# A change to a kernel

A Trainium2 kernel in raw Bass. Each change is traced through the code before it is run; then its result is given, and at the end why.

## The inputs

From the reference program:

~~~python
D_MODEL = 1024
BATCH = 1
SEQ = 256
DEPTH = 2
MEM_LEN = 256
MIX_WIDTH = D_MODEL
HG_WIDTH = MIX_WIDTH // 2
HG_HEADS = 4
HG_DK = HG_WIDTH // HG_HEADS
HG_DV = HG_WIDTH // HG_HEADS
HG_CHUNK = 64
ATT_WIDTH = MIX_WIDTH - HG_WIDTH
ATT_HEADS = 8
ATT_DH = ATT_WIDTH // ATT_HEADS
DILATED_PATTERNS = ((128, 1), (512, 4), (2048, 16))
ROPE_THETA = 10000.0
X_HEADS = 4
X_DH = D_MODEL // X_HEADS
N_GROUPS = 4
EXPERTS_PER_GROUP = 4
N_EXPERTS = N_GROUPS * EXPERTS_PER_GROUP
TOP_K_IN_GROUP = 2
EXPERT_FF = 512
NORM_EPS = 1e-6
IN_PROJ_WIDTH = 4 * HG_WIDTH + 3 * ATT_WIDTH
IN_SPLITS = (HG_WIDTH, 2 * HG_WIDTH, 3 * HG_WIDTH, 4 * HG_WIDTH,
             4 * HG_WIDTH + ATT_WIDTH, 4 * HG_WIDTH + 2 * ATT_WIDTH)
kernel_name = 'hybrid_hgrn2_dilated_attn_hmoe'
F32 = jnp.float32
_drawn_inputs = setup_inputs
def setup_inputs(seed: int = 0) -> dict:
    key = jax.random.key(seed)
    ks = jax.random.split(key, 24)
    def w(k, shape, fan_in):
        return jax.random.normal(k, shape, F32) * (fan_in ** -0.5)
    def gain(k, shape):
        return 1.0 + 0.02 * jax.random.normal(k, shape, F32)
    return {
        'x': jax.random.normal(ks[0], (BATCH, SEQ, D_MODEL), F32),
        'mem': jax.random.normal(ks[1], (BATCH, MEM_LEN, D_MODEL), F32),
        'positions': (jnp.arange(SEQ, dtype=jnp.int32)[None, :]
                      + jax.random.randint(ks[2], (BATCH, 1), 0, 4096, dtype=jnp.int32)),
        'norm_mix': gain(ks[3], (DEPTH, D_MODEL)),
        'w_in': w(ks[4], (DEPTH, D_MODEL, IN_PROJ_WIDTH), D_MODEL),
        'hg_lower_bounds': 1.0 + 0.1 * jax.random.normal(ks[5], (DEPTH, HG_WIDTH), F32),
        'hg_out_norm': gain(ks[6], (DEPTH, HG_WIDTH)),
        'w_out': w(ks[7], (DEPTH, MIX_WIDTH, D_MODEL), MIX_WIDTH),
        'norm_cross': gain(ks[8], (DEPTH, D_MODEL)),
        'norm_mem': gain(ks[9], (DEPTH, D_MODEL)),
        'wq_x': w(ks[10], (DEPTH, D_MODEL, D_MODEL), D_MODEL),
        'wkv_x': w(ks[11], (DEPTH, D_MODEL, 2 * D_MODEL), D_MODEL),
        'wo_x': w(ks[12], (DEPTH, D_MODEL, D_MODEL), D_MODEL),
        'norm_ffn': gain(ks[13], (DEPTH, D_MODEL)),
        'w_router_group': w(ks[14], (DEPTH, D_MODEL, N_GROUPS), D_MODEL),
        'w_router_expert': w(ks[15], (DEPTH, D_MODEL, N_EXPERTS), D_MODEL),
        'w_gate': w(ks[16], (DEPTH, N_EXPERTS, D_MODEL, EXPERT_FF), D_MODEL),
        'w_up': w(ks[17], (DEPTH, N_EXPERTS, D_MODEL, EXPERT_FF), D_MODEL),
        'w_down': w(ks[18], (DEPTH, N_EXPERTS, EXPERT_FF, D_MODEL), EXPERT_FF),
        'norm_final': gain(ks[19], (D_MODEL,)),
    }
def setup_inputs(seed=0):
    import zlib
    import numpy as np
    out = dict(_drawn_inputs(seed))
    spreads = {}
    factors = {'norm_cross': 4.041, 'norm_mem': 3.051, 'norm_final': 2.844}
    for name, (base, spread) in spreads.items():
        noise = np.random.default_rng([zlib.crc32(name.encode()), seed]).standard_normal(out[name].shape)
        drawn = base * np.exp(spread * noise) if base else spread * noise
        out[name] = __import__('jax').numpy.asarray(drawn.astype(out[name].dtype))
    for name, factor in factors.items():
        out[name] = (out[name] * factor).astype(out[name].dtype)
    return out
~~~

## The kernel

This version passes the check below. Parts that the changes do not touch are left out, as marked.

~~~python
import math
from contextlib import ExitStack
import numpy as np
import concourse.bass as bass
from concourse import mybir
P = 128
ALU = mybir.AluOpType
ACT = mybir.ActivationFunctionType
F32 = mybir.dt.float32
I32 = mybir.dt.int32
BF16 = mybir.dt.bfloat16
AX = mybir.AxisListType.X
D = 1024
C = D // P
T = 256
M = T // P
DEPTH = 2
# ... lines 18 to 43 left out
def job_list():
# ... lines 45 to 48 left out
    for j, some in enumerate(BETWEEN):
        jobs += some + [(f"lev{j}_{m}", "D") for m in range(M)]
# ... lines 51 to 65 left out
NAMES = [n for n, _ in JOBS]
NJ = len(JOBS)
EMPTIER = dict(JOBS)
NTH = {n: sum(w == EMPTIER[n] for _, w in JOBS[:i + 1]) for i, (n, _) in enumerate(JOBS)}
EMPTIED = {w: sum(x == w for _, x in JOBS) for w in "AD"}
# ... lines 71 to 74 left out
    bank_of, before, free, begun = {}, {}, [(i % 8, None) for i in range(1, 9)], set()
# ... lines 76 to 95 left out
def unit_places():
# ... lines 97 to 107 left out
    for layer, key, slot in order:
# ... lines 109 to 113 left out
        places[layer, key] = slot, sum(k not in ALL_SUMS for _, k in had) + 1, had[-1] if had else None
        had.append((layer, key))
    return places
PLACES = unit_places()
# ... lines 118 to 150 left out
    def __init__(self, eng, sem, base=0):
        self.eng, self.sem, self.base, self.n = eng, sem, base, 0
    def link(self, ins):
        self.n += 1
        ins.then_inc(self.sem, 1)
        self.eng.wait_ge(self.sem, self.base + self.n)
def trunk(nc, x_in, mem_in, pos_in, inv_in, gains_in, og_in, w_mix, w_router, w_experts, nf_in, out):
    ctx = ExitStack()
    with ctx:
        def sb(name, shape, dt=F32):
            return ctx.enter_context(nc.sbuf_tensor(name, shape, dt))
        def sem(name):
            return ctx.enter_context(nc.semaphore(name))
# ... lines 164 to 166 left out
        hT = sb("hT", [P, C, T])
        keys = sb("keys", [P, 2, C, T])
        memT, KT = keys[:, 0, :, :], keys[:, 1, :, :]
# ... lines 170 to 172 left out
        both = sb("both", [P, 4 * W + M * D])
        rot = both[:, 0:4 * W]
        av = late[:, 3 * M * W:].rearrange("p (m n) -> p m n", m=M)
        work = sb("work", [P, 4, HG_HEADS * T])
        S = late[:, 2 * M * W:3 * M * W].rearrange("p (m a t) -> p m a t", m=M, a=HG_HEADS)
# ... lines 178 to 185 left out
        ident = sb("ident", [P, P])
        columns = sb("columns", [P, P], BF16)
        gains = sb("gains", [P, DEPTH, 40])
# ... lines 189 to 195 left out
        before = sb("before", [P, P], BF16)
# ... lines 197 to 202 left out
        E = work[:, :, :].rearrange("p a b -> p (a b)")
        attT = xs[:, :, :].rearrange("p a (g t) -> p (a g) t", t=T)
        QxT = rot[:, :].rearrange("p (n t) -> p n t", t=T)
        Px = work[:, 0:2, :].rearrange("p m (h s) -> p m h s", s=T)
# ... lines 207 to 218 left out
        mrs = sm[:, 86:88]
# ... lines 220 to 223 left out
        banks = [ctx.enter_context(nc.psum_tensor(f"bank{i}", [P, W], F32)) for i in range(8)]
        loaded = [[sem(f"loaded{s}_{half}") for half in range(2)] for s in range(SLOTS + 4)]
        last_loaded = [[sem(f"last_loaded{s}_{c}") for c in range(4 if s < 4 else 5)] for s in range(2, 6)]
        kv_loaded, kv_done, kv_emptied = sem("kv_loaded"), sem("kv_done"), sem("kv_emptied")
        router_loaded = sem("router_loaded")
        late_reset = sem("late_reset")
        x_loaded, gains_loaded, angles_loaded = sem("x_loaded"), sem("gains_loaded"), sem("angles_loaded")
        mem_loaded = [sem(f"mem_loaded{m}") for m in range(M)]
        mem_gained = sem("mem_gained")
        og_loaded, nf_loaded = sem("og_loaded"), sem("nf_loaded")
# ... lines 234 to 240 stand in the diff
        gains_done = sem("gains_done")
        job_done = sem("job_done")
        empt = {"A": sem("emptied_by_scalar"), "D": sem("emptied_by_vector")}
        sq_done = sem("sq_done")
# ... lines 245 to 293 left out
        r_loaded = [[sem(f"r_loaded{l}_{q}") for q in range(2)] for l in range(DEPTH)]
# ... lines 295 to 303 left out
        def slot_view(slot):
            if slot < SLOTS:
                return ring[:, slot, :]
            return {LATE: late[:, :], KEYS: keys[:, :, :, :].rearrange("p a c t -> p (a c t)"), WORK: E, SPARE: both[:, :]}[slot]
        def unit(name, L=0):
            return slot_view(PLACES[L, name][0]).rearrange("p (c n) -> p c n", c=C)
        def wait_loaded(eng, L, key, half):
            slot, nth, _ = PLACES[L, key]
            eng.wait_ge(loaded[slot][half], 16 * nth)
        def wait_free(eng, L, key, half=1):
            slot, _, had = PLACES[L, key]
# ... lines 315 to 322 left out
            elif old in UNITS[:KV_UNITS]:
                eng.wait_ge(kv_done, 2 * UNITS.index(old) + 2)
            else:
                wait_job(eng, l, LAST_USE[old])
        def later(view, j):
            h = 1 << (j - 1)
            return view.rearrange("p (b u i) -> p b u i", u=2, i=h)[:, :, 1, :]
# ... lines 330 to 335 stand in the diff
        tots = []
        off = 0
        for j in range(1, 7):
            tots.append(TOT[:, :, off:off + (T >> j)])
            off += T >> j
# ... lines 341 to 379 left out
        rowsT = [hT[:, :, 0:P], hT[:, :, P:T]]
# ... lines 381 to 402 left out
        def either_way(eng, L, routed, dense, routed_first=None, routed_last=None, dense_first=None, dense_last=None):
            eng.wait_ge(flag_done, L + 1)
            fullest = eng.value_load(most[0:1, 0:1], min_val=0, max_val=T)
# ... lines 406 to 421 left out
        def _(sp):
            for m in range(M):
                sp.dma_start(E[:, m * D:(m + 1) * D], mem_in[m * P:(m + 1) * P, :]).then_inc(mem_loaded[m], 16)
            def load_half(slot, src, half):
                n = C * W // 2
                sp.dma_start(slot_view(slot)[:, half * n:(half + 1) * n], src[:, half * n:(half + 1) * n]).then_inc(loaded[slot][half], 16)
            def load(slot, src):
                for half in range(2):
                    load_half(slot, src, half)
            for L in range(DEPTH):
# ... lines 432 to 441 left out
                for i, key in enumerate(EXPERT_UNITS):
                    slot, _, had = PLACES[L, key]
# ... lines 444 to 471 left out
        def _(pe):
# ... lines 473 to 475 left out
            def open_bank(L, name):
                if BANK_BEFORE[name]:
                    wait_emptied(pe, L, BANK_BEFORE[name])
                else:
                    pe.wait_ge(kv_emptied, BANK[name] + 1 if L == 0 else 8 * L + (8 if BANK[name] == 0 else LOOP_KV))
# ... lines 481 to 483 left out
            def transposes(L, name, src, rows=P):
                b = open_bank(L, name)
                for k, s in enumerate(src):
                    last = nc.tensor.transpose(b[:, k * P:(k + 1) * P], s, ident[:, :])
                close(last)
            def by_columns(src, m, c2):
                return [src[:, m, (4 * c2 + k) * P:(4 * c2 + k + 1) * P] for k in range(4)]
            def project(L, name, lhs, m, w):
                b = open_bank(L, name)
                for c in range(C):
                    last = nc.tensor.matmul(b[:, :], lhs[:, c, m * P:(m + 1) * P], w[:, c, :], start=(c == 0), stop=(c == C - 1))
                close(last)
            def halves_of(k, steps):
                lo, hi = 2 * steps[0] - k * C, 2 * steps[-1] + 2 - k * C
                return range(max(lo, 0), max(min(hi, C), 0))
            def kv_job(j, b, w, memory, chunks=range(C), parts=None):
                for k in range(2 if j < 4 else 1):
                    for c in halves_of(k, chunks) if j < 4 else chunks:
# ... lines 502 to 505 left out
                        if j < 4:
                            n = (2 * (j % 2) + k) * P
                            last = nc.tensor.matmul(b[:, k * T:(k + 1) * T], w[:, c, n:n + P], memory[:, c, :], start=(c == 0), stop=(c == C - 1))
                        else:
                            last = nc.tensor.matmul(b[:, :], memory[:, c, (j % 2) * P:(j % 2 + 1) * P], w[:, c, :], start=(c == 0), stop=(c == C - 1))
                if chunks[-1] == C - 1:
                    last.then_inc(kv_done, 1)
            def next_kv(j, b, chunks=range(C)):
# ... lines 514 to 524 stand in the diff
                        last = nc.tensor.transpose(b[:, k * P:(k + 1) * P], s, ident[:, :])
                    last.then_inc(mem_tr, 1)
            pe.wait_ge(mem_gained, 3)
# ... lines 528 to 535 stand in the diff
                        kv_job(7, banks[0], kv_unit, memT, chunks)
                    else:
# ... lines 538 to 543 stand in the diff
                for m in range(M):
                    pe.wait_ge(normed, 6 * L + m + 1)
                    for c2 in range(2):
                        transposes(L, f"t1_{m}{c2}", by_columns(xs, m, c2))
                        if (m, c2) == (0, 1):
                            last_values(range(5, 6))
                        elif (m, c2) == (1, 1 if L else 0):
                            last_values(range(6, C))
# ... lines 552 to 597 left out
                for name, _ in FIRST_SEVENTHS:
                    seventh(name)
                for j, some in enumerate(BETWEEN):
                    for name, _ in some:
# ... lines 602 to 608 left out
                    if j == TOP:
                        pe.wait_ge(q_done, 16 * L + 2 * j)
                        pe.wait_ge(k_done, 14 * L + 2 * (j - 1))
                        tops = [open_bank(L, f"lev{j}_{m}") for m in range(M)]
# ... lines 613 to 619 left out
                    for m in range(M):
# ... lines 621 to 624 left out
                        b = open_bank(L, f"lev{j}_{m}")
# ... lines 626 to 641 left out
                for a in range(HG_HEADS):
                    last = nc.tensor.matmul(b[:, a * P:(a + 1) * P], K[:, a, 0:P], Q[:, a, P:T], start=True, stop=True)
# ... lines 644 to 670 left out
                def shares_T(k):
                    pe.wait_ge(shares_done, 6 * L + (2, 2, 4, 4, 6, 6)[k])
                    if k < 2:
                        src = [E[:, (4 * k + i) * P:(4 * k + i + 1) * P] for i in range(4)]
                    else:
                        jb, h0 = k % 2, 4 * (k // 4)
                        src = [E[:, D + (h0 + i) * T + jb * P:D + (h0 + i) * T + (jb + 1) * P] for i in range(4)]
                    transposes(L, f"et{k}", src)
                def values(g):
                    b = open_bank(L, f"ap{g}")
                    for c in range(2):
                        for u in range(2):
                            h = 4 * g + 2 * c + u
                            nc.tensor.matmul(b[DH * u:DH * (u + 1), c * T:(c + 1) * T], av[:, 0, h * DH:(h + 1) * DH],
                                             PT0[:, h, :, :].rearrange("p m t -> p (m t)"), start=True, stop=False)
                        for u in range(2):
                            h = 4 * g + 2 * c + u
                            last = nc.tensor.matmul(b[DH * u:DH * (u + 1), c * T + P:(c + 1) * T], av[:, 1, h * DH:(h + 1) * DH],
# ... lines 689 to 691 left out
                def rows_out(name, n, m, chunks):
                    w = unit(f"{name[0]}{n}", L)
                    for c in chunks:
                        last = nc.tensor.matmul(held[name[1:], n, m][:, :], hT[:, c, m * P:(m + 1) * P], w[:, c, :], start=(c == 0), stop=(c == C - 1))
# ... lines 696 to 720 left out
                for i, (n, m) in enumerate(outputs):
                    if i == 0:
# ... lines 723 to 725 left out
                        close(rows_out("owo", n, m, range(6, C)))
                    else:
                        close(rows_out("owo", n, m, range(4, C)))
# ... lines 729 to 754 left out
                def memory_scores(g, m, ready):
                    wait_emptied(pe, L, ready)
                    b = open_bank(L, f"sx{g}{m}")
                    for i in range(2):
                        h = 2 * g + i
                        for k in range(2):
                            last = nc.tensor.matmul(b[:, i * T:(i + 1) * T], QxT[:, 2 * h + k, m * P:(m + 1) * P],
                                                    KT[:, 2 * h + k, :], start=(k == 0), stop=(k == 1))
# ... lines 763 to 767 left out
                def memory_values(g):
                    wait_emptied(pe, L, f"pt{g}1")
                    for h in (2 * g, 2 * g + 1):
                        b = open_bank(L, f"px{h}")
                        for half in range(2):
                            n = h * T + half * P
# ... lines 774 to 842 left out
                def router_kv(i, chunks=range(C)):
# ... lines 844 to 854 left out
                def keep_busy():
                    if L + 1 == DEPTH:
                        wait_emptied(pe, L, BANK_BEFORE["router_kv0"])
                        nc.tensor.matmul(banks[BANK["router_kv0"]][:, :], ident[:, :], hT[:, 0:2, :], start=True, stop=True)
# ... lines 859 to 870 left out
                router_kv(0, range(6, C))
# ... lines 872 to 882 left out
                def gate_up(p):
                    for g in range(2):
                        for c in range(C):
                            if g == 0 and c % 4 == 0:
                                pe.wait_ge(r_rowsT[L], 2 * p + 1 + c // 4)
                            for b2 in range(2):
# ... lines 889 to 891 left out
                                last = nc.tensor.matmul(banks[2 + g][b2 * CAP:(b2 + 1) * CAP, :], rows_T_of(p)[:, c, b2 * CAP:(b2 + 1) * CAP],
                                                        w, start=(c == 0), stop=(c == C - 1))
                            if p == 0 and g == 0 and c == C // 2 - 1:
# ... lines 895 to 897 left out
                fullest = pe.value_load(most[0:1, 0:1], min_val=0, max_val=T)
# ... lines 899 to 902 left out
                if L + 1 < DEPTH:
                    pe.wait_ge(kv_emptied, 8 + ROUTER_KV)
                gate_up(0)
                def rows_transposes(p, c2):
                    if c2 == 0:
                        pe.wait_ge(r_loaded[L][p % 2], 16 * ((p + 1) // 2))
                        if L + 1 < DEPTH:
                            pe.wait_ge(kv_emptied, 8 + min(p - 2 + ROUTER_KV, LOOP_KV - 1) + 1 if p > 1 else 8 + ROUTER_KV)
                    for k in range(4):
                        last = nc.tensor.transpose(banks[c2][:, k * P:(k + 1) * P], rows_of[L][:, p % 2, (4 * c2 + k) * P:(4 * c2 + k + 1) * P], ident[:, :])
# ... lines 913 to 926 left out
                def turned(p):
# ... lines 928 to 935 left out
                    for half in range(2):
                        pe.wait_ge(r_act[L], 2 * p + 1 + half)
                        for k in range(2):
                            at = (2 * half + k) * P
                            last = nc.tensor.transpose(banks[ACT_BANK[half]][:, k * P:(k + 1) * P], ract_of[L][:, at:at + P], ident[:, :])
# ... lines 941 to 946 left out
                    for m in range(M):
                        last = nc.tensor.transpose(banks[7][:, m * P:(m + 1) * P], gated[:, m, :], ident[:, :])
# ... lines 949 to 976 left out
                def dense(p):
                    n4 = 4 * p + 4
                    for b2 in range(2):
                        for s in (b2, 2 + b2):
                            fill(p, s)
                            w = expert_unit(p, s).rearrange("p (c n) -> p c n", c=C)
                            for m in range(M):
                                if s < 2:
                                    pe.wait_ge(d_act[L], n4 + 2 * b2)
                                for c in range(C):
                                    last = nc.tensor.matmul(banks[(0 if s < 2 else 2) + m][:, :], hT[:, c, m * P:(m + 1) * P],
                                                            w[:, c, :], start=(c == 0), stop=(c == C - 1))
                                last.then_inc(d_jobs[L], 1)
                        for m in range(M):
                            pe.wait_ge(d_act[L], n4 + 2 * b2 + m + 1)
                            pe.wait_ge(d_actT[L], n4 + 2 * b2 + m)
                            for k in range(4):
                                last = nc.tensor.transpose(banks[4][:, k * P:(k + 1) * P], actb[:, m, k * P:(k + 1) * P], ident[:, :])
# ... lines 995 to 1012 left out
                with pe.Else():
                    if L + 1 < DEPTH:
                        pe.wait_ge(kv_emptied, 8 + ROUTER_KV)
# ... lines 1016 to 1024 left out
        def _(act):
            for l in range(DEPTH):
                act.sem_inc(d_actT[l], 4)
            act.dma_start(gains[:, :, 0:36], gains_in).then_inc(gains_loaded, 16)
            act.wait_ge(zeroed, 1)
            nc.scalar.activation(sm[:, 108:109], sm[:, 109:110], ACT.Square)
            for m in range(M):
                act.wait_ge(mem_loaded[m], 16)
                nc.scalar.activation(sq, E[:, m * D:(m + 1) * D], ACT.Square, accum_out=mss[:, m:m + 1]).then_inc(mem_sq, 1)
                act.wait_ge(mem_sq, m + 1)
            for m in range(M):
                for c2 in range(2):
                    act.wait_ge(mem_gained, 2 * m + c2 + 1)
                    nc.scalar.activation(memT[:, 4 * c2:4 * c2 + 4, m * P:(m + 1) * P],
                                         banks[4 + 2 * m + c2][:, :].rearrange("p (c t) -> p c t", c=4), ACT.Copy).then_inc(mem_kept, 1)
# ... lines 1040 to 1043 left out
            nc.scalar.activation(gains[:, :, 36:40], gains[:, :, 36:40], ACT.Exp).then_inc(lb_exp, 1)
            act.wait_ge(zeroed, 2)
            act.dma_start(by_slot.rearrange("(g p) d -> p g d", p=P), S[:, :, :, :].rearrange("p m a t -> p (m a t)").unsqueeze(1).to_broadcast([P, PAIRS, D]))\
# ... lines 1047 to 1065 left out
            for L in range(DEPTH):
                act.wait_ge(y_done, 2 * L)
                with nc.allow_non_contiguous_dma(reason="one row to all partitions"):
                    act.dma_start(og[:, :], og_in[L:L + 1, :].rearrange("l n -> (l n)").partition_broadcast(P)).then_inc(og_loaded, 16)
                def empty(name, dst, func=ACT.Copy, scale=1.0, view=None):
                    wait_job(act, L, name)
                    src = bank(name)[:, :] if view is None else view
                    nc.scalar.activation(dst, src, func, scale=scale).then_inc(empt["A"], 1)
# ... lines 1074 to 1085 stand in the diff
                    empty_kv(L + 1, j, b)
                    if j % 2 and j < 7:
                        load_kv((j + 1) // 2)
                if L == 0:
                    act.wait_ge(x_loaded, 16)
# ... lines 1091 to 1098 left out
                for name, m in (("h_3", 0), ("h_7", 1)):
                    wait_emptied(act, L, name)
                    part = F[:, :, m * P:(m + 1) * P]
                    nc.scalar.activation(part, part, ACT.Exp, scale=-1.0).then_inc(f_exp, 1)
                empty("h_4", Q[:, :, P:T], view=q_found("h_4"))
                wait_job(act, L, "m1")
                nc.scalar.activation(hi[:, 1, :], bank("m1")[:, :], ACT.Copy)
                empty("m1", hi[:, 0, :])
                for m in range(M):
                    wait_job(act, L, f"hg{m}")
                    nc.scalar.activation(gg[:, m, :], bank(f"hg{m}")[:, :], ACT.Exp, scale=-1.0).then_inc(gate_exp, 1)
                for w, name in enumerate(("qT", "kT")):
                    for m in range(M):
                        empty(f"{name}{m}", attT[:, 4 * w:4 * w + 4, m * P:(m + 1) * P], scale=(DH ** -0.5 if w == 0 else 1.0),
# ... lines 1113 to 1118 left out
                act.dma_start(og[:, 0:C * (N_GROUPS + N_EXPERTS)], w_router[L, :, :]).then_inc(router_loaded, 16)
                at = 0
                for k, (m, heads) in enumerate(SCORES):
                    act.wait_ge(max_done, 6 * L + k + 1)
                    n = (m + 1) * P
                    for h in heads:
                        e = E[:, m * D + h * n:m * D + (h + 1) * n]
# ... lines 1126 to 1140 left out
                for k, (g, m) in enumerate(SX_ORDER):
# ... lines 1142 to 1144 left out
                    for i in range(2):
                        h = 2 * g + i
                        last = nc.scalar.activation(Px[:, m, h, :], bank(f"sx{g}{m}")[:, i * T:(i + 1) * T], ACT.Exp,
                                                    bias=xmx[:, m, h:h + 1], scale=X_DH ** -0.5, accum_out=xden[:, m, h:h + 1])
# ... lines 1149 to 1153 left out
                for m in range(M):
                    last = nc.scalar.activation(lexp[:, m, :], pad8[:, m, 0:N_GROUPS], ACT.Exp, bias=ngmx[:, m:m + 1],
                                                scale=rstd[:, m:m + 1], accum_out=gsum[:, m:m + 1])
                last.then_inc(lexp_done, 1)
                act.wait_ge(lmax_done, 2 * L + 2)
                for m in range(M):
                    last = nc.scalar.activation(e2[:, m:m + 1], e2[:, m:m + 1], ACT.Exp, scale=rstd[:, m:m + 1])
# ... lines 1161 to 1166 left out
                def units_read(p, name):
                    act.wait_ge(r_jobs[L], ROUTED[L][p, name])
                    act.sem_inc(slots_read, 1)
                def routed(p):
                    if p == 0:
                        units_read(p, "half")
                        if L + 1 == DEPTH:
                            act.wait_ge(r_jobs[L], ROUTED[L][p, "gate"])
                            nc.scalar.activation(rexp_of[L], banks[2][:, :], ACT.Exp, scale=-1.0).then_inc(r_gexp[L], 1)
# ... lines 1176 to 1178 left out
                    if p or L + 1 < DEPTH:
                        nc.scalar.activation(rexp_of[L], banks[2][:, :], ACT.Exp, scale=-1.0).then_inc(r_gexp[L], 1)
# ... lines 1181 to 1183 left out
                    for half in range(2):
                        act.wait_ge(r_jobs[L], ROUTED[L][p, f"act{half}"])
                        nc.scalar.activation(ractT_of[L][:, 2 * half:2 * half + 2, :], banks[ACT_BANK[half]][:, 0:2 * P].rearrange("p (c t) -> p c t", c=2),
                                             ACT.Copy).then_inc(r_evac[L], 1)
                    act.wait_ge(r_jobs[L], ROUTED[L][p, "weights"])
                    weights = banks[7][:, 0:M * P].rearrange("p (m t) -> p m t", m=M)
                    if in_parts(L, p):
                        nc.scalar.activation(gatedT, weights, ACT.Copy, accum_out=gate_of_slot).then_inc(r_evac[L], 1)
                    else:
                        nc.scalar.activation(gatedT, weights, ACT.Copy).then_inc(r_evac[L], 1)
                    if p + 3 < PAIRS:
                        load_rows(p + 3)
                    for n in range(2):
                        act.wait_ge(r_jobs[L], ROUTED[L][p, f"down{n}"])
                        if in_parts(L, p):
                            act.wait_ge(r_evac[L], EVACUATIONS * p + 3)
                            nc.scalar.activation(y_high[:, n * W:(n + 1) * W], banks[5 + n][:, :], ACT.Copy, scale=gate_of_slot).then_inc(r_evac[L], 1)
                        else:
                            nc.scalar.activation(yrows[:, n * W:(n + 1) * W], banks[5 + n][:, :], ACT.Copy).then_inc(r_evac[L], 1)
                    act.sem_inc(slots_read, 1)
                    if in_parts(L, p):
                        for n in range(2):
                            act.wait_ge(r_rest[L], 4 * p + 2 * n + 1)
                            nc.scalar.activation(y_mid[:, n * W:(n + 1) * W], y_rest, ACT.Copy).then_inc(r_mid[L], 1)
                    if L + 1 < DEPTH and ROUTER_KV + p < LOOP_KV:
                        next_kv(ROUTER_KV + p, banks[0])
                def dense(p):
                    n4 = 4 * p + 4
                    for b2 in range(2):
                        for m in range(M):
                            act.wait_ge(d_jobs[L], DENSE_JOBS * p + 10 * b2 + m + 1)
                            act.wait_ge(d_act[L], n4 + 2 * b2)
                            nc.scalar.activation(gexp[:, m, :], banks[m][:, :], ACT.Exp, scale=minus_rstd[:, m:m + 1]).then_inc(d_gexp[L], 1)
                        for m in range(M):
                            act.wait_ge(d_jobs[L], DENSE_JOBS * p + 10 * b2 + 4 + 3 * m + 1)
                            nc.scalar.activation(actT[:, :, :], banks[4][:, :].rearrange("p (c t) -> p c t", c=4), ACT.Copy)\
# ... lines 1220 to 1232 left out
        def _(pool):
# ... lines 1234 to 1244 left out
            nc.gpsimd.memset(ident[:, :], 0.0).then_inc(ident_done, 1)
            pool.wait_ge(ident_done, 1)
            nc.gpsimd.affine_select(out=ident[:, :], in_=ident[:, :], compare_op=ALU.not_equal, fill=1.0, base=0,
                                    pattern=[[-1, P]], channel_multiplier=1).then_inc(ident_done, 1)
# ... lines 1249 to 1252 left out
            def root(dst, src, n, width):
                link(nc.gpsimd.tensor_scalar(dst, src, 1.0 / n, EPS, ALU.mult, ALU.add))
                return nc.gpsimd.tensor_tensor(dst, dst, expo[:, 0:width], ALU.pow)
            for m in range(M):
                pool.wait_ge(mem_sq, m + 1)
                root(mrs[:, m:m + 1], mss[:, m:m + 1], D, 1).then_inc(mem_rstd, 1)
# ... lines 1259 to 1265 stand in the diff
                    for m in range(M):
                        pool.wait_ge(sq_done, 6 * L + 2 * k + m + 1)
                        if L and k == 0:
                            add_halves(m)
# ... lines 1270 to 1272 left out
                def h_weights(i, dst, one, two):
                    minus(dst, one, two, ALU.subtract).then_inc(h_weight_sum, 1)
# ... lines 1275 to 1286 left out
                if L:
                    pool.wait_ge(kv_done, 8 * L + 8)
# ... lines 1289 to 1313 left out
                for j in range(7):
                    h = 1 << j
                    tj = [F] + tots
                    for m in range(M):
                        kv = K[:, :, m * P:(m + 1) * P].rearrange("p a (b u i) -> p a b u i", u=2, i=h)[:, :, :, 0, :]
                        tv = tj[j][:, :, m * (P // h):(m + 1) * (P // h)].rearrange("p a (b u) -> p a b u", u=2)[:, :, :, 1]
                        wait_job(pool, L, f"lev{j + 1}_{m}")
                        nc.gpsimd.tensor_tensor(kv, kv, tv.unsqueeze(3).to_broadcast([P, HG_HEADS, P // (2 * h), h]), ALU.mult)\
# ... lines 1322 to 1332 left out
                fullest = pool.value_load(most[0:1, 0:1], min_val=0, max_val=T)
# ... lines 1334 to 1345 left out
        def _(dve):
            chain = Chain(dve, dve_chain)
            link = chain.link
            V = nc.vector
            for l in range(DEPTH):
# ... lines 1351 to 1360 stand in the diff
                    dve.wait_ge(mem_tr, 2 * m + c2 + 1)
                    V.tensor_tensor(hT[:, 4 * c2:4 * c2 + 4, m * P:(m + 1) * P],
# ... lines 1363 to 1368 stand in the diff
            link(V.tensor_tensor(mx, lb[0], lb[1], ALU.max))
            V.tensor_tensor(ex[0], lb[0], mx, ALU.subtract)
            V.tensor_tensor(ex[1], lb[1], mx, ALU.subtract).then_inc(lb_max, 1)
            dve.wait_ge(angles_loaded, 32)
            link(V.tensor_copy(posf, early[:, 0:M].bitcast(I32)))
# ... lines 1374 to 1384 left out
            for table, shift in ((red, 0.25), (ang, 0.0)):
                link(V.tensor_scalar(turns, ang, 1.0 / two_pi, shift, ALU.mult, ALU.add))
                link(V.tensor_scalar(turns, turns, MAGIC, None, ALU.add))
                link(V.tensor_scalar(turns, turns, MAGIC, None, ALU.subtract))
                link(V.scalar_tensor_tensor(table, turns, -c1, ang, ALU.mult, ALU.add))
                link(V.scalar_tensor_tensor(table, turns, -c2, table, ALU.mult, ALU.add))
                link(V.scalar_tensor_tensor(table, turns, -c3, table, ALU.mult, ALU.add))
                if shift:
# ... lines 1393 to 1398 stand in the diff
            tmp = PT[:, 2, 0, :].bitcast(I32)
            ge, le, m4, m16 = (PT[:, 2, k, :] for k in range(1, 5))
            V.tensor_scalar(ge, dif, float(P), None, ALU.is_ge)
            V.tensor_scalar(le, dif, float(P), None, ALU.is_le)
            link(V.tensor_scalar(tmp, dif, 3, None, ALU.bitwise_and))
# ... lines 1404 to 1432 left out
            link(V.tensor_tensor(lb[1], ex[0], ex[1], ALU.add))
            V.tensor_tensor(lb[0], ex[0], ex[0], ALU.subtract)
            link(V.tensor_tensor(lb[1], lb[1], ex[0], ALU.subtract))
            for l in range(DEPTH):
                last = V.tensor_scalar(ex[l], lb[l], -1.0, 1.0, ALU.mult, ALU.add)
# ... lines 1438 to 1443 stand in the diff
            for L in range(DEPTH):
                def emptied(ins):
                    ins.then_inc(empt["D"], 1)
                def rows_T(t, m, g0):
                    for c2 in range(2):
                        wait_job(dve, L, f"{t}_{m}{c2}")
                        emptied(V.tensor_tensor(hT[:, 4 * c2:4 * c2 + 4, m * P:(m + 1) * P],
                                                bank(f"{t}_{m}{c2}")[:, :].rearrange("p (c t) -> p c t", c=4),
                                                gains[:, L, g0 + 4 * c2:g0 + 4 * c2 + 4].unsqueeze(2).to_broadcast([P, 4, P]), ALU.mult))
# ... lines 1453 to 1461 left out
                def add_seventh(name, dst, src, ready):
                    wait_emptied(dve, L, ready)
                    wait_job(dve, L, name)
                    return V.tensor_tensor(dst, bank(name)[:, :], src, ALU.add)
# ... lines 1466 to 1477 left out
                for a in range(HG_HEADS):
                    last = V.tensor_scalar(F[:, a, :], F[:, a, :], gains[:, L, 36 + a:37 + a], gains[:, L, 32 + a:33 + a], ALU.mult, ALU.add)
# ... lines 1480 to 1483 left out
                def rotate(w, m):
# ... lines 1485 to 1489 left out
                    cs = cosT[:, m, :].unsqueeze(1).unsqueeze(1).to_broadcast([P, ATT_HEADS, 2, 32])
                    sn = sinT[:, m, :].unsqueeze(1).unsqueeze(1).to_broadcast([P, ATT_HEADS, 2, 32])
# ... lines 1492 to 1506 left out
                for j, some in enumerate(BETWEEN):
# ... lines 1508 to 1523 left out
                    for m in range(M):
                        wait_job(dve, L, f"lev{j}_{m}")
                        found = bank(f"lev{j}_{m}")
                        if j == TOP:
                            emptied(V.tensor_copy(S[0:HALF, m, :, HALF:P], found[HALF * m:HALF * (m + 1), 0:HG_HEADS * HALF].rearrange("p (a t) -> p a t", t=HALF)))
                        elif j:
                            h = 1 << (j - 1)
                            for i in range(2):
                                rows, cols = slice(HALF * i, HALF * (i + 1)), slice(HALF * i, HALF * (i + 1))
                                into = S[rows, m, :, cols].rearrange("p a (b u i) -> p a b u i", u=2, i=h)[:, :, :, 1, :]
                                mask = later(lev[rows, j, cols], j).bitcast(I32).unsqueeze(1).to_broadcast([HALF, HG_HEADS, QUARTER // h, h])
                                copied = V.copy_predicated(into, mask, found[rows, 0:HG_HEADS * QUARTER].rearrange("p (a b i) -> p a b i", a=HG_HEADS, i=h))
                            emptied(copied)
                        else:
                            for i in range(2):
                                own = slice(HALF * i, HALF * (i + 1))
                                copied = V.copy_predicated(S[own, m, :, own], lev[own, 0, own].bitcast(I32).unsqueeze(1).to_broadcast([HALF, HG_HEADS, HALF]),
# ... lines 1541 to 1545 left out
                        else:
# ... lines 1547 to 1549 left out
                            V.tensor_tensor(qv, qv, tv.unsqueeze(3).to_broadcast([P, HG_HEADS, P // (2 * h), h]), ALU.mult)\
# ... lines 1551 to 1559 left out
                for m in range(M):
# ... lines 1561 to 1563 left out
                    V.tensor_tensor(yh, yh, hrs[:, m, :].unsqueeze(2).to_broadcast([P, HG_HEADS, P]), ALU.mult).then_inc(y_done, 1)
                def score_part(k):
                    m, heads = SCORES[k]
                    n, nh, h0 = (m + 1) * P, len(heads), heads[0]
                    eh = E[:, m * D:m * D + ATT_HEADS * n].rearrange("p (g u n) -> p g u n", u=2, n=n)
                    at = sum(len(heads) for _, heads in SCORES[:k])
                    return eh[:, h0 // 2:h0 // 2 + nh, h0 % 2, :], at, n, nh
                def score_max(k):
                    wait_job(dve, L, f"s{k}")
                    e, at, n, nh = score_part(k)
                    src = bank(f"s{k}")[:, :].rearrange("p (g n) -> p g n", n=n)
                    if SCORES[k][0]:
                        V.tensor_tensor(e[:, :, 0:P], src[:, :, 0:P], bias10[:, :].unsqueeze(1).to_broadcast([P, nh, P]), ALU.add)
                    last = V.tensor_tensor(e[:, :, n - P:n], src[:, :, n - P:n], bias0[:, :].unsqueeze(1).to_broadcast([P, nh, P]), ALU.add)
# ... lines 1578 to 1580 left out
                def score_share(k):
# ... lines 1582 to 1585 left out
                    V.tensor_tensor(e, e, rd.unsqueeze(2).to_broadcast([P, nh, n]), ALU.mult).then_inc(shares_done, 1)
# ... lines 1587 to 1597 left out
                emptied(V.tensor_copy(hT[:, 4:6, :], bank("ap0")[:, :].rearrange("p (a t) -> p a t", t=T)))
# ... lines 1599 to 1602 left out
                def q_weights(i, dst, one, two):
                    V.tensor_tensor(dst, one, two, ALU.subtract).then_inc(q_weight_sum, 1)
                    dve.wait_ge(q_weight_sum, 4 * L + i)
                def p_weights(i, dst, one, two):
                    V.tensor_tensor(dst, one, two, ALU.subtract).then_inc(p_weight_sum, 1)
                    dve.wait_ge(p_weight_sum, 4 * L + i)
                def q_tokens(i, dst, one, two, op):
                    V.tensor_tensor(dst, one, two, op).then_inc(q_token_sum, 1)
                    dve.wait_ge(q_token_sum, 4 * L + i)
                def p_tokens(i, dst, one, two, op):
                    V.tensor_tensor(dst, one, two, op).then_inc(p_token_sum, 1)
# ... lines 1614 to 1655 left out
                def memory_max(g, m):
                    wait_job(dve, L, f"sx{g}{m}")
                    mv = xmx[:, m, 2 * g:2 * g + 2]
                    link(V.tensor_reduce(mv, bank(f"sx{g}{m}")[:, :].rearrange("p (h s) -> p h s", s=T), AX, ALU.max, negate=True))
                    V.tensor_scalar(mv, mv, X_DH ** -0.5, None, ALU.mult).then_inc(xmax_done, 1)
                def memory_share(g, m):
# ... lines 1662 to 1665 left out
                    V.tensor_tensor(px, px, rd.unsqueeze(2).to_broadcast([P, 2, T]), ALU.mult).then_inc(px_scaled, 1)
# ... lines 1667 to 1671 left out
                def values_kept(h):
                    wait_job(dve, L, f"px{h}")
                    emptied(V.tensor_copy(hT[:, 2 * h:2 * h + 2, :], bank(f"px{h}")[:, :].rearrange("p (a t) -> p a t", t=T)))
# ... lines 1675 to 1749 left out
                V.tensor_tensor(e2.unsqueeze(2), top8[:, :, 1:2], top8[:, :, 0:1], ALU.subtract).then_inc(lmax_done, 1)
# ... lines 1751 to 1757 left out
                dve.sem_inc(flag_done, 1)
# ... lines 1759 to 1765 left out
                def rows_transposed(p, c2, job):
                    dve.wait_ge(r_jobs[L], job)
                    V.tensor_tensor(rows_T_of(p)[:, 4 * c2:4 * c2 + 4, :], banks[c2][:, :].rearrange("p (c t) -> p c t", c=4),
                                    gains[:, L, 24 + 4 * c2:28 + 4 * c2].unsqueeze(2).to_broadcast([P, 4, P]), ALU.mult).then_inc(r_rowsT[L], 1)
                for c2 in range(2):
                    rows_transposed(0, c2, ROUTED[L][0, f"first{c2}"])
                def taken(semaphore, value):
                    dve.wait_ge(semaphore, value)
                    dve.sem_inc(slots_read, 1)
                def add_pair(p):
                    for n, m in out_order(p):
# ... lines 1777 to 1779 left out
                        if p + 1 == PAIRS:
                            dve.wait_ge(r_added[L], 4 * PAIRS + 1 + 2 * m + n)
                            dve.sem_inc(x_done, 1)
# ... lines 1783 to 1850 left out
                def all_added():
                    dve.wait_ge(d_added[L], 8 * PAIRS + 8)
                    dve.sem_inc(x_done, 4)
# ... lines 1854 to 1895 left out
~~~

## The check

Each version is built for the chip and then run in the instruction-level simulator with its race detector on. The run must end, and the outputs must be finite and agree with the reference within bounds. A version can fail by a data race, a semaphore race, a deadlock, NaN or inf, wrong values, a read of memory that it has not written, or a refusal by the build. The simulator fills memory that was never written with NaN and refuses most reads of bytes that still belong to an earlier tile.

## Change 1, to the kernel above

~~~diff
--- before.py
+++ after.py
@@ -234,7 +234,8 @@
         iota_done, masks_done, tables_done = sem("iota_done"), sem("masks_done"), sem("tables_done")
         zeroed = sem("zeroed")
         ident_done = sem("ident_done")
-        mem_sq, mem_rstd, mem_scaled, mem_tr, mem_kept = (sem(n) for n in ("mem_sq", "mem_rstd", "mem_scaled", "mem_tr", "mem_kept"))
+        mem_sq, mem_rstd, mem_tr, mem_kept = (sem(n) for n in ("mem_sq", "mem_rstd", "mem_tr", "mem_kept"))
+        mem_spread, mem_turned, mem_row, keys_scaled = (sem(n) for n in ("mem_spread", "mem_turned", "mem_row", "keys_scaled"))
         trig_arg = sem("trig_arg")
         lb_exp = sem("lb_exp")
         lb_max = sem("lb_max")
@@ -330,6 +331,8 @@
         def shares_to(k):
             h0 = 4 * (k if k < 2 else k // 4)
             return PT1[:, h0:h0 + 4, :] if k in (3, 5) else PT0[:, h0:h0 + 4, 0 if k < 2 else 1, :]
+        mem_factors = E[:, M * D:M * D + T]
+        mem_spreads = E[:, M * D + T:M * D + 2 * T]
         final_gain = lev[:, :, :].rearrange("p a t -> p (a t)")
         router = og[:, 0:C * (N_GROUPS + N_EXPERTS)].rearrange("p (c n) -> p c n", c=C)
         kv_unit = late[:, 0:C * W].rearrange("p (c n) -> p c n", c=C)
@@ -514,11 +517,11 @@
                 pe.wait_ge(kv_loaded, 16 * (j // 2 + 1))
                 kv_job(j, b, kv_unit, memT, chunks)
             pe.wait_ge(ident_done, 2)
-            for _ in range(14):
+            for _ in range(4):
                 nc.tensor.matmul(banks[0][:, 0:P], ident[:, :], ident[:, :], start=True, stop=True)
             memrow = E[:, 0:M * D].rearrange("p (m d) -> p m d", m=M)
             for m in range(M):
-                pe.wait_ge(mem_scaled, m + 1)
+                pe.wait_ge(mem_loaded[m], 16)
                 for c2 in range(2):
                     b = banks[4 + 2 * m + c2]
                     for k, s in enumerate(by_columns(memrow, m, c2)):
@@ -528,8 +531,12 @@
             def layers_from(L, sums_read=None):
                 if L == 0:
                     for j in range(7):
-                        if j == 4:
+                        if j == 1:
                             pe.wait_ge(mem_kept, 4)
+                            pe.wait_ge(mem_spread, 2)
+                            for m in range(M):
+                                last = nc.tensor.transpose(banks[7][:, m * P:(m + 1) * P], mem_spreads[:, m * P:(m + 1) * P], ident[:, :])
+                            last.then_inc(mem_turned, 1)
                         kv_job(j, banks[j], unit(UNITS[j // 2]), hT, parts=lambda half: wait_loaded(pe, L, UNITS[j // 2], half))
                 def last_values(chunks):
                     if L:
@@ -538,6 +545,8 @@
                         kv_job(7, banks[7], unit("v1"), hT, chunks)
                 if L:
                     pe.wait_ge(kv_loaded, 64)
+                else:
+                    pe.wait_ge(mem_row, 1)
                 last_values(range(5))
                 if sums_read:
                     sums_read()
@@ -1074,12 +1083,18 @@
                 def halves(name):
                     return bank(name)[:, :].rearrange("p (a t) -> p a t", a=2)
                 def empty_kv(l, j, b):
+                    if l == 0 and j < 4:
+                        act.wait_ge(keys_scaled, j + 1)
+                        act.sem_inc(kv_emptied, 1)
+                        return
                     act.wait_ge(kv_done, 8 * l + j + 1)
                     if j < 4:
                         dst, src = KT[:, 2 * j:2 * j + 2, :], b[:, :].rearrange("p (a t) -> p a t", a=2)
                     else:
                         dst, src = Vx[:, j % 2, ((j - 4) // 2) * W:((j - 4) // 2 + 1) * W], b[:, :]
-                    nc.scalar.activation(dst, src, ACT.Copy).then_inc(kv_emptied, 1)
+                    if l == 0:
+                        act.wait_ge(mem_rstd, M)
+                    nc.scalar.activation(dst, src, ACT.Copy, scale=1.0 if l else mrs[:, j % 2:j % 2 + 1]).then_inc(kv_emptied, 1)
                 def load_kv(u):
                     act.dma_start(late[:, 0:C * W], w_mix[L + 1, u, :, :]).then_inc(kv_loaded, 16)
                 def next_kv(j, b):
@@ -1259,7 +1274,9 @@
             pool.wait_ge(gains_loaded, 16)
             pool.wait_ge(mem_kept, 4)
             for l in range(1, DEPTH):
-                nc.gpsimd.tensor_tensor(memT[:, :, :], memT[:, :, :], gains[:, l, 16:24].unsqueeze(2).to_broadcast([P, C, T]), ALU.mult)\
+                link(nc.gpsimd.tensor_tensor(memT[:, :, :], memT[:, :, :], gains[:, l, 16:24].unsqueeze(2).to_broadcast([P, C, T]), ALU.mult))
+                pool.wait_ge(mem_row, 1)
+                nc.gpsimd.tensor_tensor(memT[:, :, :], memT[:, :, :], mem_factors.unsqueeze(1).to_broadcast([P, C, T]), ALU.mult)\
                   .then_inc(memg_done, 1)
             for L in range(DEPTH):
                 def norm(k):
@@ -1351,10 +1368,6 @@
                 dve.sem_inc(d_act[l], 4)
                 dve.sem_inc(d_added[l], 8)
                 dve.sem_inc(r_added[l], 4)
-            for m in range(M):
-                dve.wait_ge(mem_loaded[m], 16)
-                dve.wait_ge(mem_rstd, m + 1)
-                V.tensor_scalar(E[:, m * D:(m + 1) * D], E[:, m * D:(m + 1) * D], mrs[:, m:m + 1], None, ALU.mult).then_inc(mem_scaled, 1)
             dve.wait_ge(gains_loaded, 16)
             for m in range(M):
                 for c2 in range(2):
@@ -1363,6 +1376,10 @@
                                     banks[4 + 2 * m + c2][:, :].rearrange("p (c t) -> p c t", c=4),
                                     gains[:, 0, 16 + 4 * c2:20 + 4 * c2].unsqueeze(2).to_broadcast([P, 4, P]), ALU.mult)\
                      .then_inc(mem_gained, 1)
+            dve.wait_ge(ident_done, 2)
+            for m in range(M):
+                dve.wait_ge(mem_rstd, m + 1)
+                V.tensor_scalar(mem_spreads[:, m * P:(m + 1) * P], ident[:, :], 0.0, mrs[:, m:m + 1], ALU.mult, ALU.add).then_inc(mem_spread, 1)
             lb = [gains[:, l, 32:36] for l in range(DEPTH)]
             ex = [gains[:, l, 36:40] for l in range(DEPTH)]
             mx, tot = early[:, 100:104], early[:, 104:108]
@@ -1393,6 +1410,8 @@
                     link(V.tensor_scalar(table, table, HALF_PI, None, ALU.add))
                 link(V.tensor_scalar(table, table, 3.1415925, -3.1415925, ALU.min, ALU.max))
             V.tensor_copy(sm[:, 106:107], sm[:, 107:108]).then_inc(trig_arg, 1)
+            dve.wait_ge(mem_turned, 1)
+            V.tensor_copy(mem_factors, banks[7][:, 0:T]).then_inc(mem_row, 1)
             dve.wait_ge(iota_done, 2)
             dve.wait_ge(zeroed, 2)
             dif, fi, pi = (PT[:, 0, 0, :].bitcast(I32), PT[:, 1, 0, :].bitcast(I32), PT[:, 1, 1, :].bitcast(I32))
@@ -1438,6 +1457,11 @@
             last.then_inc(gains_done, 1)
             dve.wait_ge(tables_done, 1)
             dve.wait_ge(gains_done, 1)
+            dve.wait_ge(mem_row, 1)
+            for j in range(4):
+                dve.wait_ge(kv_done, j + 1)
+                V.tensor_tensor(KT[:, 2 * j:2 * j + 2, :], banks[j][:, :].rearrange("p (a t) -> p a t", a=2),
+                                mem_factors.unsqueeze(1).to_broadcast([P, 2, T]), ALU.mult).then_inc(keys_scaled, 1)
             def scale_tile(L, k, m):
                 dve.wait_ge(rstd_done, 6 * L + 2 * k + m + 1)
                 V.tensor_scalar(xs[:, m, :], x[:, m, :], rstd[:, m:m + 1], None, ALU.mult).then_inc(normed, 1)
~~~

### Trace

1. Hunks in order.
 - Semaphores: `mem_scaled` goes; `mem_spread`, `mem_turned`, `mem_row`, `keys_scaled` come, net +3.
 - Views: `mem_factors = E[:, 2048:2304]`, `mem_spreads = E[:, 2304:2560]`.
 - PE prologue: 4 warm-up matmuls instead of 14; the memory transposes wait on `mem_loaded[m]`.
 - PE, `L == 0`: the `mem_kept` wait moves from `j == 4` to `j == 1`; two transposes go to `banks[7]`, then `mem_turned`.
 - PE: `mem_row` wait before `last_values` in layer 0.
 - ACT `empty_kv`: for l = 0 and j < 4 only a wait on `keys_scaled` and a `sem_inc`; for j >= 4 a scale from `mrs`.
 - Pool: a second multiply of `memT`, by `mem_factors`.
 - DVE: row scaling removed; spreads written; `mem_factors` copied from bank 7; keys scaled from banks 0 to 3 into `KT`.

2. Is the algebra kept? Before, rows were scaled by rstd per token before transposing. Now raw rows are transposed, and `hT` gets raw memory times gain 0. Spreads hold `0.0 * ident + mrs[:, m]`, so every column of row p is rstd of token p. Transposed, `banks[7][q, m*128 + p] = mrs[p, m]` for every q. A key tile has features on partitions and tokens on the free axis (`a=2`, t = 256), so multiplying by `mem_factors.unsqueeze(1)` over `[P, 2, T]` scales each token. Correct for j = 0 to 3, destination `KT[:, 2j:2j+2, :]`, the same as before.

3. Values: job j >= 4 uses `memory[:, c, (j % 2) * P:...]` as lhsT, so tokens of tile j % 2 are the output partitions. The scale `mrs[:, j % 2:j % 2 + 1]` matches: j = 4 takes tile 0, j = 5 tile 1, j = 7 tile 1. A per-partition scale is something an ACTIVATE takes, by the Trainium skill's ScalarE page. For l = 1 the scale is 1.0.

4. Layer 1: ACT keeps raw `memT`. Pool multiplies by gain 1, `link` waits for that write, then waits `mem_row` and multiplies by the factors, raising `memg_done` once, as before (DEPTH - 1 = 1). Operand shapes are `[P, 8, 256]`, all in SBUF, so Pool touches no PSUM. `mem_factors` is written by DVE under `mem_row`. Does anything between the two multiplies read a half-scaled `memT`? The increment sits only on the second one, so its threshold cannot be met early.

5. First reads of raw rows: PE waits `mem_loaded[m] >= 16`, the full DMA count. ACT also reads the same rows for the squares; two readers do not conflict. The removed DVE block was the only in-place writer of those rows, so its removal leaves nothing for PE to race with. ACT's reads precede `mem_rstd`, hence `mem_spread`, hence the later PE work.

6. Bank 7. Its first content is the m = 1, c2 = 1 memory transpose, read by DVE (`mem_gained` 4) and ACT (`mem_kept` 4). ACT waits `mem_gained` 4 before its last copy, so PE's `mem_kept` 4 at j = 1 covers both readers. Banks 4 to 6, used from j = 4, are covered by the same earlier wait. After the new transposes DVE waits `mem_turned` 1 and reads `banks[7][:, 0:T]`; PE writes bank 7 next in `last_values(range(5))`, after `mem_row` 1. No overlap between the two engines. In between PE writes only banks 1 to 6. A transpose with default flags followed by `start=(c == 0)` in job 7 overwrites, so no stale accumulation.

7. Banks 0 to 3: DVE waits `kv_done` j + 1, while PE is on banks j + 1 and later. PE reuses bank b through `open_bank`, which waits `kv_emptied` b + 1. ACT's `sem_inc` for j follows `keys_scaled` j + 1, which sits on the DVE instruction that reads the bank. Is a sequencer increment safe here? It signals DVE's work, already waited for by that same sequencer, not an unfinished activation. The increments of j = 4 and up come from later activations, so the count stays ordered if jobs are emptied in index order; the calling loop is left out.

8. Deadlock walk. PE at j = 1 needs `mem_kept` 4 (ACT prologue) and `mem_spread` 2. DVE writes the spreads right after `mem_gained` 4, needing `ident_done` 2 and `mem_rstd` 2 from Pool, which needs `mem_sq` 2 from ACT. None needs j = 1 of PE. DVE then does bounds and angles and waits `mem_turned`: PE reaches it after job 0, whose weights SP loads. Pool blocks on `mem_row`; DVE's visible waits between the spreads and `mem_row` are `angles_loaded`, `mem_turned` and its own chain, so there is no return edge; some lines there are left out. `iota_done` is waited for after `mem_row`, and nothing shows it behind Pool's block.

9. DVE's key loop comes after `tables_done` and `gains_done`. ACT's `empty_kv` is defined inside the layer loop, so its calls come after `lb_exp`. Could ACT block on `keys_scaled` before making the tables? The lines between `lb_exp` and the layer loop are left out; tables made there close no cycle. The loop needs `kv_done` 1 to 4, and PE gets through j = 0 to 3 needing nothing from DVE's later work. `mem_row` in DVE program order precedes that loop. `scale_tile` follows, so `normed` is only delayed.

10. Space under the new views. `E` is 4 x 1024 = 4096 floats; memory rows fill 0 to 2047, new columns end at 2560, in bounds. DVE writes all 256 spread columns and all 256 factor columns before their reads. Do `sq`, `early` or the angle tables lie in columns 2048 to 2559? Their definitions are left out. `early` receives the position DMA and `sq` is written by ACT's squares, so an alias would be a race; no printed line shows one.

11. Among the later users of those columns, attention scores write up to `E[:, 1024 + 8*256]`, long after. They follow layer 0 normalisation, whose rstd comes from Pool after the `memg_done` multiply in program order, each Pool core taking instructions in order by the Trainium skill's GPSIMD page. That page warns that Pool order does not join the cores, but full completion of the later rstd instruction needs every core, and each finished the factor read first. DVE's own factor reads precede its layer loop. A weight load into slot `WORK` depends on `wait_free` lines left out.

12. `KT` readers: PE's memory scores need the DVE writes. They are ordered through `keys_scaled`, ACT's wait and `kv_emptied`. `mrs` is now read until job 7 of layer 0; a reuse of `sm[:, 86:88]` is not printed, and ACT waits `mem_rstd` 2 before the read.

13. Legality: `tensor_scalar` with an immediate 0.0 and a `[P, 1]` fp32 operand fits the VectorE scalar rules. The key multiply has one PSUM input and one SBUF input, within the one-PSUM-input limit. Fp32 transposes from SBUF to PSUM are ordinary. `ident` is finite, so 0.0 times it gives no NaN. Three more semaphores against the 256 on the core, of which some are reserved: the total cannot be formed.

14. Weighing: the printed orders all close. The riskiest new access is the reuse of bank 7, closed by `pe.wait_ge(mem_kept, 4)` before and `pe.wait_ge(mem_row, 1)` after. The residual risk is a hidden alias of `E[:, 2048:2560]`, which would show as a race. A pass is forecast.

Verdict before the run: it passes the check (chance of passing: 75 in 100).

### Result

The version passed the check. It also gave the right result on a Trainium2 chip.

## Why change 1 passed

A near version failed with a data race:

~~~text
PsumBankConflict: PSUM bank conflict (core 0): PE WRITE(bank7) and the earlier DVE READ(bank7) both use PSUM bank 7, partitions 0-31, and nothing orders them: the earlier instruction is DVE instruction #29 and engine PE is only synchronized with DVE instructions through #6.
Prior Instruction I-11002 : DVE TensorCopy wait:S[mem_turned]>=1 out=[dt.float32@work_set+2048:[[4096, 128], [1, 256]]] in=[dt.float32@bank7_set:[[512, 128], [1, 256]]]  update:S[mem_row]++1
[cut]
~~~

From that version to this one:

~~~diff
--- before.py
+++ after.py
@@ -546,4 +546,6 @@
                 if L:
                     pe.wait_ge(kv_loaded, 64)
+                else:
+                    pe.wait_ge(mem_row, 1)
                 last_values(range(5))
                 if sums_read:
~~~

The easiest place to break is bank 7 in layer 0. PE transposes the spread rstd values into `banks[7]` at `j == 1`. DVE copies `banks[7][:, 0:T]` to `mem_factors` only after its angle arithmetic. PE meanwhile runs jobs 1 to 6 in banks 1 to 6, then starts job 7 in the same bank with `last_values(range(5))`. The line that orders this is `pe.wait_ge(mem_row, 1)` in the new `else`, because `mem_row` is raised by the copy itself.

The near version lacks only those two lines. Its message pairs the PE write of bank 7 with the DVE TensorCopy that waits `mem_turned` and updates `mem_row`. It says PE knows DVE only through #6, while the copy is #29. #6 is likely the second spread write: four `mem_gained` products, then two spreads raising `mem_spread` to 2.

The rule comes from the message and the Trainium skill's PSUM page: accesses by two engines to one bank and quadrant must be ordered. The page adds that the chip does not arbitrate and colliding reads can return wrong data. Whether the near version collides on a chip is not run. The earlier reuse of bank 7 is closed by `pe.wait_ge(mem_kept, 4)`, and the scaling is algebraically the same, per token for keys and per partition for values.

The trace in hindsight. The forecast was right. Step 6 decided it: it names the DVE read after `mem_turned` and the PE write held by `mem_row` 1. The message's output at `work_set+2048`, 256 wide with row 4096, agrees with the placement in steps 1 and 10. Steps 7, 8, 9, 10 and 11 leaned on left-out lines: the order in which ACT empties the jobs, the unseen waits, the place of the table work, a possible alias of `E[:, 2048:2560]`, and `wait_free` for the `WORK` slot. Step 12 left a reuse of `sm[:, 86:88]` open, and step 13 the semaphore total. The simulator pass settles these for the checker in this program; the separate chip run shows only a right result there.

To carry over. When a change borrows a PSUM bank for a short transpose, check that the bank's next matmul is ordered after the instruction that reads the borrowed data (here by a wait on the semaphore that this instruction raises), besides checking that earlier readers of the bank are done.
